# A change to a kernel

A Trainium2 kernel in Tile for eight cores. Each change is traced through the code before it is run; then its result is given, and at the end why.

## The inputs

From the reference program:

~~~python
D_MODEL = 1024
BATCH = 1
SEQ = 512
DEPTH = 2
HEAD_DIM = 64
N_HEADS = D_MODEL // HEAD_DIM
N_KV = 4
HPG = N_HEADS // N_KV
Q_WIDTH = N_HEADS * HEAD_DIM
KV_WIDTH = N_KV * HEAD_DIM
CMP_LEN = 32
CMP_STRIDE = 16
CMP_HIDDEN = 256
SLC_LEN = 64
N_SELECT = 16
NSA_WINDOW = 512
NSA_QBLK = 64
NSA_IN = Q_WIDTH + 6 * KV_WIDTH + 3 * N_HEADS
NSA_SPLITS = (Q_WIDTH, Q_WIDTH + KV_WIDTH, Q_WIDTH + 2 * KV_WIDTH, Q_WIDTH + 3 * KV_WIDTH,
              Q_WIDTH + 4 * KV_WIDTH, Q_WIDTH + 5 * KV_WIDTH, Q_WIDTH + 6 * KV_WIDTH)
SWA_WINDOW = 128
SWA_QBLK = 128
N_BUCKETS = 32
MAX_DISTANCE = 128
N_EXPERTS = 16
N_GROUPS = 4
EXPERTS_PER_GROUP = N_EXPERTS // N_GROUPS
TOP_K = 2
D_EXPERT = 256
N_A_LAYERS = max(1, DEPTH // 2)
N_B_LAYERS = DEPTH - N_A_LAYERS
ALPHA = (2.0 * DEPTH) ** 0.25
BETA = (8.0 * DEPTH) ** -0.25
LN_EPS = 1e-5
NEG = -1e30
ATTN_SCALE = HEAD_DIM ** -0.5
kernel_name = 'nsa_swa_sink_yoco_grouped_moe'
_drawn_inputs = setup_float32
def setup_float32(seed: int = 0) -> dict:
    key = jax.random.key(0)
    ks = jax.random.split(key, 24)
    D = D_MODEL
    nrm = lambda k, shape, s: jax.random.normal(k, shape, jnp.float32) * s
    return {
        'x': nrm(ks[0], (BATCH, SEQ, D), 1.0),
        'c': nrm(ks[1], (BATCH, D), 1.0),
        'nsa_w_in': nrm(ks[2], (N_A_LAYERS, D, NSA_IN), D ** -0.5),
        'cmp_k_w1': nrm(ks[3], (N_A_LAYERS, CMP_LEN * HEAD_DIM, CMP_HIDDEN), (CMP_LEN * HEAD_DIM) ** -0.5),
        'cmp_k_w2': nrm(ks[4], (N_A_LAYERS, CMP_HIDDEN, HEAD_DIM), CMP_HIDDEN ** -0.5),
        'cmp_v_w1': nrm(ks[5], (N_A_LAYERS, CMP_LEN * HEAD_DIM, CMP_HIDDEN), (CMP_LEN * HEAD_DIM) ** -0.5),
        'cmp_v_w2': nrm(ks[6], (N_A_LAYERS, CMP_HIDDEN, HEAD_DIM), CMP_HIDDEN ** -0.5),
        'cmp_k_pos': nrm(ks[7], (N_A_LAYERS, CMP_LEN, HEAD_DIM), 0.1),
        'cmp_v_pos': nrm(ks[8], (N_A_LAYERS, CMP_LEN, HEAD_DIM), 0.1),
        'nsa_w_out': nrm(ks[9], (N_A_LAYERS, Q_WIDTH, D), Q_WIDTH ** -0.5 * BETA),
        'swa_w_q': nrm(ks[10], (N_B_LAYERS, D, Q_WIDTH), D ** -0.5),
        'swa_sinks': nrm(ks[11], (N_B_LAYERS, N_HEADS), 0.5),
        'swa_w_out': nrm(ks[12], (N_B_LAYERS, Q_WIDTH, D), Q_WIDTH ** -0.5 * BETA),
        'shared_w_kv': nrm(ks[13], (D, 2 * KV_WIDTH), D ** -0.5),
        'rel_bias': nrm(ks[14], (N_BUCKETS, N_HEADS), 0.5),
        'router_w': nrm(ks[15], (D, N_EXPERTS), D ** -0.5),
        'router_b': nrm(ks[16], (N_EXPERTS,), 0.01),
        'moe_w_gate': nrm(ks[17], (DEPTH, N_EXPERTS, D, D_EXPERT), D ** -0.5),
        'moe_w_up': nrm(ks[18], (DEPTH, N_EXPERTS, D, D_EXPERT), D ** -0.5),
        'moe_w_down': nrm(ks[19], (DEPTH, N_EXPERTS, D_EXPERT, D), D_EXPERT ** -0.5 * BETA),
        'ada_w': nrm(ks[20], (DEPTH, D, 6 * D), 0.1 * D ** -0.5),
        'ada_b': nrm(ks[21], (DEPTH, 6 * D), 0.02),
        'ln_g': 1.0 + nrm(ks[22], (DEPTH, 2, D), 0.02),
        'ln_b': nrm(ks[23], (DEPTH, 2, D), 0.02),
    }
def setup_float32(seed=0):
    import zlib
    import numpy as np
    out = dict(_drawn_inputs(seed))
    spreads = {}
    factors = {'cmp_k_pos': 14.961, 'swa_sinks': 8.0}
    for name, (base, spread) in spreads.items():
        noise = np.random.default_rng([zlib.crc32(name.encode()), seed]).standard_normal(out[name].shape)
        drawn = base * np.exp(spread * noise) if base else spread * noise
        out[name] = __import__('jax').numpy.asarray(drawn.astype(out[name].dtype))
    for name, factor in factors.items():
        out[name] = (out[name] * factor).astype(out[name].dtype)
    return out
def setup_inputs():
    return {k: jnp.asarray(v).astype(jnp.bfloat16) for k, v in setup_float32(0).items()}
~~~

## The kernel

This version passes the check below. Parts that the changes do not touch are left out, as marked.

~~~python
import numpy as np
import ml_dtypes
import concourse.bass as bass
from concourse import mybir
BF = mybir.dt.bfloat16
F32 = mybir.dt.float32
ALU = mybir.AluOpType
ACT = mybir.ActivationFunctionType
AX = mybir.AxisListType
GROUPS = [list(range(8))]
ALPHA = 4.0 ** 0.25
LN_EPS = 1e-5
NEGV = -1e30
CORES = ("core_a", "core_b", "hbm")
def input_shard_spec():
    return {
        "c": (None, CORES),
        "ada_w": (None, CORES, None),
        "moe_w_gate": (None, CORES, None, None),
        "moe_w_up": (None, CORES, None, None),
        "moe_w_down": (None, CORES, None, None),
    }
def _bucket(d):
    d = np.asarray(d)
    df = np.maximum(d, 1).astype(np.float32)
    large = 16 + (np.log(df / np.float32(16)) / np.float32(np.log(128 / 16)) * np.float32(16)).astype(np.int32)
    large = np.minimum(large, 31)
    return np.where(d < 16, np.maximum(d, 0), large)
def _consts():
    bf = ml_dtypes.bfloat16
    eye = np.eye(128, dtype=np.float32)
    ident = np.concatenate([eye, eye[::-1]], axis=1).astype(bf)
    onehot = np.zeros((32, 512), np.float32)
    i = np.arange(512)
    onehot[_bucket(511 - i), i] = 1.0
    sel = np.zeros((16, 16, 128), np.float32)
    for e in range(16):
        sel[e, e, :] = 1.0
    mask1 = np.zeros((8, 192), np.float32)
    mask1[0, :128] = NEGV
    mask1[1, :64] = NEGV
    lower = np.zeros((4, 4, 4), np.float32)
    for a in range(4):
        for b in range(a):
            lower[:, a, b] = 1.0
    gw = np.array([4.0, 3.0, 2.0, 1.0], np.float32)
    small = np.concatenate([lower.reshape(1, 64), gw.reshape(1, 4)], axis=1)
    return {
        "ident": ident,
        "onehot": onehot.astype(bf),
        "sel": sel.reshape(16, 2048).astype(bf),
        "mask1": mask1.astype(bf),
        "small": small.astype(np.float32),
    }
def kernel(tc, ins, outs):
    _body(tc, ins, outs[0])
def _body(tc, ins, out, dbg=None):
    nc = tc.nc
    K = {k: nc.inline_tensor(v, name="k_" + k) for k, v in _consts().items()}
    pid = nc.partition_id()
    from contextlib import ExitStack
    with ExitStack() as es:
        W = es.enter_context(tc.sbuf_pool(name="w", bufs=1))
        S = es.enter_context(tc.sbuf_pool(name="s", bufs=1))
        T = es.enter_context(tc.sbuf_pool(name="t", bufs=2))
        PB = es.enter_context(tc.psum_pool(name="pb", bufs=4))
        PT_ = es.enter_context(tc.psum_pool(name="pt", bufs=3))
        PA = es.enter_context(tc.psum_pool(name="pa", bufs=1))
        DR = es.enter_context(tc.tile_pool(name="dr", bufs=1, space=bass.MemoryType.DRAM))
        def big(shape, dt=F32):
            return PB.tile(shape, dt, name="big", tag="big")
        def trp(shape, dt=BF):
            return PT_.tile(shape, dt, name="tr", tag="tr")
        sy = nc.sync
        ET = mybir.EngineType
        es.enter_context(tc.manual_schedule(engines={ET.SP, ET.PE, ET.Activation, ET.DVE}))
        sc_ = nc.scalar
        warm = S.tile([1, 1], F32, name="warm")
        nc.vector.memset(warm[:], 1.0)
        warm2 = S.tile([1, 1], F32, name="warm2")
        ident2 = S.tile([128, 256], BF, name="ident2")
        sc_.dma_start(out=ident2[:], in_=K["ident"][:, :])
        ident = ident2[:, 0:128]
        antij = ident2[:, 128:256]
        nc.scalar.activation(warm2[:], warm[:], ACT.Tanh)
        onehot = S.tile([32, 512], BF, name="onehot")
        sc_.dma_start(out=onehot[:], in_=K["onehot"][:, :])
        c_sb = S.tile([128, 1], BF, name="c_sb")
        sy.dma_start(out=c_sb[:], in_=ins["c"][:, :].rearrange("o p -> p o"), allow_slow_non_contiguous=True)
        ada_w = ins["ada_w"]
        ada0 = W.tile([128, 6144], BF, name="ada0", tag="ada")
        sy.dma_start(out=ada0[:, 0:2048], in_=ada_w[0, :, 0:2048])
        rb_w = S.tile([32, 18], BF, name="rb_w")
        sy.dma_start(out=rb_w[:, 0:16], in_=ins["rel_bias"][:, :])
        sy.dma_start(out=rb_w[:, 16:18], in_=ins["rel_bias"][:, bass.ds(pid * 2, 2)])
        x_sb = W.tile([128, 4, 1024], BF, name="x_sb", tag="x")
        xv = ins["x"][0, :, :].rearrange("(t p) d -> p t d", p=128)
        for t in range(2):
            sy.dma_start(out=x_sb[:, 2 * t:2 * t + 2, :], in_=xv[:, 2 * t:2 * t + 2, :])
        gid = pid // 2
        w_in = ins["nsa_w_in"]
        def wcols(start, n):
            return w_in[0, :, bass.ds(start, n)].rearrange("(k p) c -> p k c", p=128)
        w_q = W.tile([128, 8, 128], BF, name="w_q0")
        w_k = W.tile([128, 8, 2, 128], BF, name="w_k0")
        w_c = W.tile([128, 8, 128], BF, name="w_c0")
        w_v = W.tile([128, 8, 176], BF, name="w_v0")
        def kvcol(s):
            return 1024 + 256 * s + gid * 64
        ve = nc.vector
        qz = [S.tile([128, 512], BF, name=f"qz{h}") for h in range(2)]
        vp = S.tile([128, 4, 2, 192], BF, name="vp")
        vc = S.tile([64, 128], BF, name="vc")
        gk = S.tile([128, 2, 32], BF, name="gk")
        gv = S.tile([128, 2, 2, 32], BF, name="gv")
        vrow = S.tile([18, 1056], BF, name="vrow")
        ones = S.tile([128, 128], BF, name="ones")
        qd = S.tile([128, 8, 128], BF, name="qd")
        w1row = S.tile([16, 256], BF, name="w1row")
        ve.memset(vrow[:, 512:1056], NEGV)
        ve.memset(w1row[:], NEGV)
        ve.memset(qz[0][64:128, :], 0.0)
        ve.memset(qz[1][0:64, :], 0.0)
        ve.memset(vp[:, :, :, 0:64], 0.0)
        ve.memset(vp[:, :, :, 128:192], 0.0)
        cth = S.tile([128, 1], F32, name="cth")
        nc.scalar.activation(cth[:], c_sb[:], ACT.Tanh, scale=0.5)
        ct2 = S.tile([128, 1], F32, name="ct2")
        nc.vector.scalar_tensor_tensor(ct2[:], cth[:], 1.0, c_sb[:], ALU.add, ALU.mult)
        cond = S.tile([128, 1], BF, name="cond")
        nc.vector.tensor_scalar(cond[:], ct2[:], 0.5, None, ALU.mult)
        def ada_mm(ps, o, src, c0, c1):
            for ct in range(c0, c1):
                nc.tensor.matmul(ps[:, o + ct - c0:o + ct - c0 + 1], lhsT=src[:, ct * 128:(ct + 1) * 128],
                                 rhs=cond[:], start=True, stop=True, skip_group_check=True)
        def gather(*pairs, pat="R p f -> S p R f", how="repeat"):
            with tc.collective(replica_groups=GROUPS, shared_outs=[e for _, e in pairs], sems=len(pairs)) as cc:
                incs = [cc.remote_dma_broadcast_einops(e, m, remote_sem=cc.sems[i], **{how: pat}) for i, (m, e) in enumerate(pairs)]
                for i, (m, e) in enumerate(pairs):
                    cc.wait_inc(cc.sems[i], incs[i], acquire=[e])
        A2A = "R p S f -> S p R f"
        def keep_warm(n, acc=False):
            d = PA.tile([128, 512], F32, name="d", tag="acc") if acc else big([128, 512])
            for _ in range(n):
                nc.tensor.matmul(d[:], lhsT=ident, rhs=strip[0][:, 0:512], start=True, stop=True, skip_group_check=True)
        def table(func):
            nc.scalar.activation(warm2[:], warm[:], func)
        adps = PA.tile([128, 16], F32, name="adps", tag="acc")
        ada_mm(adps, 0, ada0, 0, 16)
        admA = S.tile([128, 16], F32, name="admA")
# ... lines 151 to 155 left out
        vdr = DR.tile([18, 1056], BF, name="vdr")
        w1dr = DR.tile([16, 256], BF, name="w1dr")
        par1 = S.tile([96, 128], BF, name="par1")
        sc_.dma_start(out=par1[:], in_=ins["ada_b"][:, :].rearrange("l (c p) -> (l c) p", p=128))
        sc_.dma_start(out=vdr[:], in_=vrow[:])
        adeA = S.tile([128, 8, 16], F32, name="adeA")
        dmz = DR.tile([1, 16], F32, name="dmz")
        sy.dma_start(out=dmz[:], in_=admA[0:1, :])
        gather((admA[:], adeA[:]))
        for kh in range(2):
            sy.dma_start(out=w_q[:, 4 * kh:4 * kh + 4, :], in_=wcols(pid * 128, 128)[:, 4 * kh:4 * kh + 4, :])
        sy.dma_start(out=w_k[:, :, 0, 0:64], in_=wcols(kvcol(2), 64))
        for b, s in ((0, 3), (1, 5)):
            sy.dma_start(out=w_v[:, :, b * 64:(b + 1) * 64], in_=wcols(kvcol(s), 64))
        sy.dma_start(out=w_v[:, :, 128:176], in_=w_in[0, :, 2560:2608].rearrange("(k p) c -> p k c", p=128))
        strip = [S.tile([128, 912], BF, name=f"strip{h}") for h in range(2)]
# ... lines 172 to 176 left out
        sy.dma_start(out=w_k[:, :, 1, 0:64], in_=wcols(kvcol(4), 64))
        w1 = W.tile([128, 32, 256], BF, name="w1", tag="w1")
        for b, nm in ((0, "cmp_k_w1"), (1, "cmp_v_w1")):
            sy.dma_start(out=w1[64 * b:64 * b + 64, :, :], in_=ins[nm][0, :, :].rearrange("(l d) h -> d l h", d=64))
        w2k = S.tile([128, 2, 128], BF, name="w2k")
        w2v = S.tile([128, 2, 64], BF, name="w2v")
        sy.dma_start(out=w2k[:, :, 0:64], in_=ins["cmp_k_w2"][0, :, :].rearrange("(m p) d -> p m d", p=128))
        sy.dma_start(out=w2v[:], in_=ins["cmp_v_w2"][0, :, :].rearrange("(m p) d -> p m d", p=128))
        sy.dma_start(out=ada0[:, 2048:6144], in_=ada_w[0, :, 2048:6144])
        xo_sb = S.tile([64, 1024], BF, name="xo_sb")
        sy.dma_start(out=xo_sb[:], in_=ins["x"][0, bass.ds(pid * 64, 64), :])
        wo = [W.tile([128, 8, 1024], BF, name="wo0", tag="wo")]
        wov = ins["nsa_w_out"][0, :, :].rearrange("(r p) n -> p r n", p=128)
        for h in range(4):
            sy.dma_start(out=wo[0][:, 2 * h:2 * h + 2, :], in_=wov[:, 2 * h:2 * h + 2, :])
        rw_b = S.tile([128, 8, 16], BF, name="rw_b")
        sy.dma_start(out=rw_b[:], in_=ins["router_w"][:, :].rearrange("(k p) e -> p k e", p=128))
        rbias_b = S.tile([64, 16], BF, name="rbias_b")
        sy.dma_start(out=rbias_b[:], in_=ins["router_b"][:].partition_broadcast(64))
        sel = S.tile([16, 256], BF, name="sel")
        sy.dma_start(out=sel[:], in_=K["sel"][:, bass.ds(pid * 256, 256)])
        small = S.tile([64, 68], F32, name="small")
        sy.dma_start(out=small[:], in_=K["small"][0, :].partition_broadcast(64))
        wg, wu, wd = {}, {}, {}
        def load_gu(l, e):
            wg[l, e] = W.tile([128, 8, 256], BF, name=f"wg{l}{e}", tag=f"wg{e}")
            wu[l, e] = W.tile([128, 8, 256], BF, name=f"wu{l}{e}", tag=f"wu{e}")
            sy.dma_start(out=wg[l, e][:], in_=ins["moe_w_gate"][l, e, :, :].rearrange("(k p) h -> p k h", p=128))
            sy.dma_start(out=wu[l, e][:], in_=ins["moe_w_up"][l, e, :, :].rearrange("(k p) h -> p k h", p=128))
        def load_d(l, es=(0, 1)):
            if l not in wd:
                wd[l] = W.tile([128, 2, 2, 1024], BF, name=f"wd{l}", tag="wd" if l == 0 else "ada")
            for e in es:
                sy.dma_start(out=wd[l][:, e], in_=ins["moe_w_down"][l, e, :, :].rearrange("(m p) n -> p m n", p=128))
        load_gu(0, 0)
        w_kv = W.tile([128, 8, 512], BF, name="w_kv", tag="x")
        ada1 = W.tile([128, 6144], BF, name="ada1", tag="ada")
        w_q1 = W.tile([128, 8, 1024], BF, name="w_q1", tag="w1")
        wq1v = ins["swa_w_q"][0, :, :].rearrange("(k p) c -> p k c", p=128)
        def load_wq1(h):
            sy.dma_start(out=w_q1[:, 2 * h:2 * h + 2, :], in_=wq1v[:, 2 * h:2 * h + 2, :])
        hT = W.tile([128, 8, 512], BF, name="hT", tag="hT")
# ... lines 219 to 226 left out
        parT = S.tile([128, 192], F32, name="parT")
# ... lines 228 to 232 left out
        adaT = S.tile([128, 96], F32, name="adaT")
        nc.vector.tensor_reduce(adaT[:, 0:16], adeA[:].rearrange("p r c -> p c r"), axis=AX.X, op=ALU.add)
        nc.vector.tensor_tensor(adaT[:, 0:16], adaT[:, 0:16], adab[:, 0:16], ALU.add)
        sc1 = S.tile([128, 8], F32, name="sc1")
# ... lines 237 to 244 left out
        par2 = S.tile([96, 128], BF, name="par2")
# ... lines 246 to 249 left out
        def proj(lhs_of_k):
            p = big([128, 512])
            for k in (0, 2, 1, 3, 4, 6, 5, 7):
                nc.tensor.matmul(p[:], lhsT=lhs_of_k(k), rhs=hT[:, k, :], start=(k == 0), stop=(k == 7))
            return p
# ... lines 255 to 263 left out
        kT = [S.tile([128, 512], BF, name=f"kT{b}") for b in range(2)]
        gth = S.tile([128, 4, 48], F32, name="gth")
        gsel = S.tile([128, 4, 3, 2], F32, name="gsel")
        def k_proj(b):
            pk = proj(lambda k: w_k[:, k, b, :])
            nc.scalar.copy(kT[b][:], pk[:])
        def v_proj(ts):
            for t in ts:
                pv = trp([128, 176], F32)
                for k in range(8):
                    nc.tensor.matmul(pv[:], lhsT=hT[:, k, t * 128:(t + 1) * 128], rhs=w_v[:, k, :], start=(k == 0), stop=(k == 7))
                nc.vector.tensor_copy(vp[:, t, :, 64:128], pv[:, 0:128].rearrange("p (b d) -> p b d", b=2))
                nc.scalar.activation(gth[:, t, :], pv[:, 128:176], ACT.Tanh, scale=0.5)
        def gates0():
            gview = gth[:].rearrange("p t (b h) -> p t b h", b=3)
            nc.vector.tensor_scalar(gsel[:], gview[:, :, :, bass.ds(pid * 2, 2)], 1.0, 0.5, ALU.add, ALU.mult)
        NK = [(qt + 1) * 128 for qt in range(4)]
        pe_, mx, sm, rs, ptT = {}, {}, {}, {}, {}
        po = PA.tile([128, 4, 128], F32, name="po", tag="acc")
        started = set()
        sps0 = {}
        def s_mm(qt, b):
            nk = NK[qt]
            per = 1 if nk > 256 else 2
            sps0[qt, b] = []
            for h0 in range(0, 2, per):
                sp = big([128, 512])
                sps0[qt, b].append(sp)
                for ii in range(per):
                    h = h0 + ii
                    o = sp[:, ii * nk:(ii + 1) * nk]
                    nc.tensor.matmul(o, lhsT=qz[h][:, qt * 128:(qt + 1) * 128], rhs=kT[b][:, 0:nk], start=True, stop=False, skip_group_check=True)
                    nc.tensor.matmul(o, lhsT=antij, rhs=strip[h][:, 384 - qt * 128:512], start=False, stop=True, skip_group_check=True)
        def s_sm(qt, b):
# ... lines 298 to 300 left out
            pe_[u] = T.tile([128, 2, 512], BF, name="pt", tag="pt", bufs=5)
            mx[u] = S.tile([128, 2], F32, name=f"mx{qt}{b}")
            sm[u] = S.tile([128, 2], F32, name=f"sm{qt}{b}")
# ... lines 304 to 309 left out
        def s_unit(qt, b):
            s_mm(qt, b)
            s_sm(qt, b)
        def n_unit(qt, b, pool=False):
            u = qt, b
            nk = NK[qt]
            rs[u] = S.tile([128, 2], F32, name=f"rs{qt}{b}")
            nc.vector.reciprocal(rs[u][:], sm[u][:])
            nc.vector.tensor_tensor(rs[u][:], rs[u][:], gsel[:, qt, 1 + b, :], ALU.mult)
            if pool:
                nc.gpsimd.tensor_tensor(pe_[u][:, :, 0:nk], pe_[u][:, :, 0:nk], rs[u][:].unsqueeze(2).to_broadcast([128, 2, nk]), ALU.mult)
                return
            for h in range(2):
                nc.vector.tensor_scalar(pe_[u][:, h, 0:nk], pe_[u][:, h, 0:nk], rs[u][:, h:h + 1], None, ALU.mult)
        def tp_unit(qts, b, eng):
# ... lines 325 to 331 left out
            t = T.tile([128, 8, 128], BF, name="ptT", tag="ptT", bufs=4)
            if eng == "a":
                nc.scalar.copy(t[:, 0:o], tp[:, 0:o])
            else:
                nc.vector.tensor_copy(t[:, 0:o], tp[:, 0:o])
# ... lines 337 to 340 left out
        def pv_unit(qt, b):
            for h in range(2):
                for kb in range(qt + 1):
                    lv = vp[:, kb, b, 64:192] if h == 0 else vp[:, kb, b, 0:128]
                    nc.tensor.matmul(po[:, qt, :], lhsT=lv, rhs=ptT[qt, b][:, h * (qt + 1) + kb, :], start=(qt not in started), stop=False, skip_group_check=True)
                    started.add(qt)
        pcm = []
        def c_part(j):
            if j == 0:
                pcm.extend(trp([128, 2, 32], F32) for _ in range(2))
            m, lh = j // 2, j % 2
            for l in range(16 * lh, 16 * lh + 16):
                for b in range(2):
                    nc.tensor.matmul(pcm[b][:, m, 0:31], lhsT=w1[64 * b:64 * b + 64, l, m * 128:(m + 1) * 128],
                                     rhs=kblk[64 * b:64 * b + 64, l, 0:31], start=(l == 0), stop=(l == 31),
                                     skip_group_check=True)
        nc.tensor.matmul(po[:].rearrange("p t q -> p (t q)"), lhsT=ident[64:128, :], rhs=qz[0][64:128, :], start=True, stop=False, skip_group_check=True)
        started.update(range(4))
        pq = proj(lambda k: w_q[:, k, :])
        nc.scalar.mul(qz[0][0:64, :], pq[0:64, :], 0.125)
        nc.vector.tensor_scalar(qz[1][64:128, :], pq[64:128, :], 0.125, None, ALU.mult)
        k_proj(0)
        v_proj((0, 1))
# ... lines 364 to 371 left out
        kblk = S.tile([128, 32, 32], BF, name="kblk")
        for lh in range(2):
            nc.vector.tensor_tensor(
                kblk[:, 16 * lh:16 * lh + 16, 0:31],
                pc[:, :].rearrange("p (n l) -> p l n", l=16)[:, :, lh:lh + 31],
                posT[:, 16 * lh:16 * lh + 16].unsqueeze(2).to_broadcast([128, 16, 31]), ALU.add)
        s_unit(1, 0)
        s_unit(0, 0)
# ... lines 380 to 390 left out
        sy.dma_start(out=w_kv[:], in_=ins["shared_w_kv"][:, :].rearrange("(k p) c -> p k c", p=128))
        load_wq1(0)
        pcx = [p[:, :, 0:31] for p in pcm]
        g1_ = S.tile([128, 2, 2, 31], F32, name="g1_")
# ... lines 395 to 408 left out
        kcmp = S.tile([128, 32], BF, name="kcmp")
# ... lines 410 to 424 left out
        for qt in range(4):
            for h in range(2):
                nc.tensor.matmul(psc[:, qt, h, :], lhsT=qz[h][:, qt * 128:(qt + 1) * 128], rhs=kcmp[:], start=True, stop=False, skip_group_check=True)
                x0 = 415 - qt * 128
                nc.tensor.matmul(psc[:, qt, h, :], lhsT=antij, rhs=strip[h][:, x0:x0 + 497:16], start=False, stop=True, skip_group_check=True)
# ... lines 430 to 432 left out
        mxc = S.tile([128, 8], F32, name="mxc")
        nc.vector.tensor_reduce(mxc[:], pscv, axis=AX.X, op=ALU.max)
        nc.vector.tensor_scalar(mxc[:], mxc[:], -1e29, None, ALU.max)
        pcs = S.tile([128, 8, 32], F32, name="pcs")
        nc.vector.tensor_tensor(pcs[:], pscv, mxc[:].unsqueeze(2).to_broadcast([128, 8, 32]), ALU.subtract)
        nc.scalar.activation(pcs[:], pcs[:], ACT.Exp)
        pv_unit(1, 0)
# ... lines 440 to 446 left out
        smc = S.tile([128, 8], F32, name="smc")
# ... lines 448 to 451 left out
        pcb = S.tile([128, 8, 32], BF, name="pcb")
        nc.vector.tensor_tensor(pcb[:], pcs[:], smc[:].unsqueeze(2).to_broadcast([128, 8, 32]), ALU.mult)
        tp_unit((1, 0), 1, "v")
        pv_unit(2, 1)
# ... lines 456 to 458 left out
        pct = S.tile([64, 4, 128], BF, name="pct")
        nc.scalar.copy(pct[:], ptc[:])
        pv_unit(1, 1)
        pv_unit(0, 1)
        keep_warm(1)
        nc.tensor.matmul(po[:].rearrange("p t q -> p (t q)"), lhsT=vc[:], rhs=pct[:].rearrange("p t q -> p (t q)"), start=False, stop=False, skip_group_check=True)
        osend = S.tile([128, 512], BF, name="osend", tag="osend")
        pof = po[:].rearrange("p t q -> p (t q)")
        nc.scalar.copy(osend[:], pof)
        adps2 = trp([128, 32], F32)
        ada_mm(adps2, 0, ada0, 16, 48)
        admB = S.tile([128, 32], F32, name="admB")
        nc.vector.tensor_copy(admB[:], adps2[:])
        adeB = S.tile([128, 8, 32], F32, name="adeB", tag="ade")
        orecv = S.tile([128, 8, 64], BF, name="orecv")
        lna = S.tile([128, 64], F32, name="lna")
        nc.vector.tensor_scalar(lna[:], parT[:, 96:160], ALPHA, None, ALU.mult)
        xr0 = S.tile([128, 8, 64], F32, name="xr0", tag="xa")
# ... lines 477 to 480 left out
        rwf = S.tile([128, 8, 16], F32, name="rwf")
        nc.vector.tensor_copy(rwf[:], rw_b[:])
        rbf = S.tile([64, 16], F32, name="rbf")
        nc.vector.tensor_copy(rbf[:], rbias_b[:])
        keep_warm(5)
        table(ACT.Abs_reciprocal_sqrt)
        with tc.collective(replica_groups=GROUPS, shared_outs=[orecv[:], adeB[:]], sems=2) as cc:
            i0 = cc.remote_dma_broadcast_einops(orecv[:], osend[:].rearrange("p (s f) -> p s f", s=8), remote_sem=cc.sems[0], rearrange=A2A)
            i1 = cc.remote_dma_broadcast_einops(adeB[:], admB[:], remote_sem=cc.sems[1], repeat="R p f -> S p R f")
            cc.wait_inc(cc.sems[0], i0, acquire=[orecv[:]])
            cc.wait_inc(cc.sems[1], i1, acquire=[adeB[:]])
        dmy = DR.tile([4, 64], BF, name="dmy")
        sy.dma_start(out=dmy[0:1, :], in_=orecv[0:1, 0, :])
        load_gu(0, 1)
        load_d(0, (0,))
        def acol(l, comp):
            return adaT[:, l * 48 + comp * 8:l * 48 + comp * 8 + 8]
        def col3(ap, n=8):
            return ap.unsqueeze(2).to_broadcast([128, n, 64])
        def mid3(ap, n=8):
            return ap.unsqueeze(1).to_broadcast([128, n, 64])
        gcol = {}
        gb = {}
        def fold(l, comp):
            g1 = S.tile([128, 8], F32, name=f"g1_{l}{comp}")
            nc.vector.tensor_scalar(g1[:], acol(l, comp), 1.0, None, ALU.add)
            gcol[l, comp] = g1
        def foldgb(l, s, lm, sh, sc):
            sc1_ = S.tile([128, 8], F32, name=f"sc1_{l}{s}")
            Gt = S.tile([128, 8], F32, name=f"G_{l}{s}")
            Bt = S.tile([128, 8], F32, name=f"B_{l}{s}")
            gb[l, s] = (Gt, Bt)
            o = (l * 2 + s) * 8
            nc.vector.tensor_scalar(sc1_[:], acol(lm, sc), 1.0, None, ALU.add)
            nc.vector.tensor_tensor(Gt[:], lng[:, o:o + 8], sc1_[:], ALU.mult)
            nc.vector.tensor_tensor(Bt[:], lnb[:, o:o + 8], sc1_[:], ALU.mult)
            nc.vector.tensor_tensor(Bt[:], Bt[:], acol(lm, sh), ALU.add)
        dg = {}
        def diag(key, G, tag):
            d = W.tile([128, 8, 128], BF, name=f"dg_{key}", tag=tag) if isinstance(tag, str) else tag
            d = d[:] if isinstance(tag, str) else d
            nc.gpsimd.tensor_tensor(d, ident.unsqueeze(1).to_broadcast([128, 8, 128]), G.unsqueeze(2).to_broadcast([128, 8, 128]), ALU.mult)
            dg[key] = d
        nc.vector.tensor_reduce(adaT[:, 16:24], adeB[:, :, 0:8].rearrange("p r c -> p c r"), axis=AX.X, op=ALU.add)
# ... lines 525 to 530 left out
        fold(0, 5)
        def scaled(hp, d, zz, nmu, cs=range(8)):
            for c in cs:
                nc.tensor.matmul(hp[:, c, :], lhsT=d[:, c, :], rhs=zz[:, 0, c, :], start=False, stop=False, skip_group_check=True)
        def centred(hp, d, nmu):
            for c in range(8):
                nc.tensor.matmul(hp[:, c, :], lhsT=d[:, c, :], rhs=nmu[:], start=False, stop=False, skip_group_check=True)
        def clear(hp):
            nc.tensor.matmul(hp[:].rearrange("p a t -> p (a t)"), lhsT=ident[64:128, :], rhs=qz[0][64:128, :], start=True, stop=False, skip_group_check=True)
        def ln_a(l, s, y, xr, groups, keys, pre=None):
            g1 = gcol[l, 2 if s == 0 else 5]
            z = S.tile([128, 8, 64], F32, name="z", tag="z")
            zz = S.tile([128, 2, 8, 64], BF, name="zz", tag="zz")
# ... lines 544 to 546 left out
            def stats(a, b):
                for c in range(a, b):
                    for i in range(2):
                        nc.tensor.matmul(st[i][:], lhsT=ones[:], rhs=zz[:, i, c, :], start=(c == 0), stop=(c == 7))
            for gi, (a, b) in enumerate(groups):
# ... lines 552 to 555 left out
                elif l == 0 and s == 0:
                    nc.scalar.copy(zz[:, 0, a:b], z[:, a:b])
                else:
                    nc.gpsimd.tensor_copy(zz[:, 0, a:b], z[:, a:b])
# ... lines 560 to 564 left out
            mu2 = T.tile([128, 64], F32, name="mu2", tag="mu2")
            nc.scalar.square(mu2[:], st[0][:])
            nmu = T.tile([128, 64], BF, name="nmu", tag="nmu")
# ... lines 568 to 575 left out
            var = T.tile([128, 64], F32, name="var", tag="var")
            nc.vector.scalar_tensor_tensor(var[:], st[1][:], LN_EPS, mu2[:], ALU.add, ALU.subtract)
            nc.vector.tensor_scalar(var[:], var[:], LN_EPS, None, ALU.max)
            rstd = T.tile([128, 64], F32, name="rstd", tag="rstd")
            nc.scalar.activation(rstd[:], var[:], ACT.Abs_reciprocal_sqrt)
            mu = T.tile([128, 64], F32, name="mu", tag="mu")
            nc.scalar.copy(mu[:], st[0][:])
            return z, mu, rstd, hps
        def norm_p(dst, hp, rstd, B, steps, after=None):
            h = S.tile([128, 8, 64], F32, name="hn", tag="h32")
            for op, eng, a, b in steps:
                if op == "m":
                    eng.tensor_tensor(h[:, a:b], hp[:, a:b], mid3(rstd[:], b - a), ALU.mult)
                else:
                    eng.tensor_tensor(dst[:, a:b], h[:, a:b], col3(B[:, a:b], b - a), ALU.add)
                    if after:
                        after(a, b)
        EARLY = (("m", nc.vector, 0, 2), ("m", nc.vector, 2, 4), ("a", nc.vector, 0, 2), ("a", nc.vector, 2, 4), ("m", nc.vector, 4, 8), ("a", nc.vector, 4, 8))
        BOTH = (("m", nc.vector, 0, 4), ("a", nc.gpsimd, 0, 4), ("m", nc.vector, 4, 8), ("a", nc.vector, 4, 8))
        def affine(dst, xn, G, B, eng):
            eng.tensor_tensor(dst[:], xn[:], col3(G), ALU.mult)
            eng.tensor_tensor(dst[:], dst[:], col3(B), ALU.add)
        def affine_b(dst, xn, G, B):
            for c in range(8):
                if c % 2 == 0:
                    nc.scalar.activation(dst[:, c, :], xn[:, c, :], ACT.Identity, bias=B[:, c:c + 1], scale=G[:, c:c + 1])
                else:
                    nc.vector.tensor_scalar(dst[:, c, :], xn[:, c, :], G[:, c:c + 1], B[:, c:c + 1], ALU.mult, ALU.add)
        def lncols(l, s):
            o = (l * 2 + s) * 8
            return lng[:, o:o + 8], lnb[:, o:o + 8]
        def lncols_a(l, s):
            o = (l * 2 + s) * 8
            return lna[:, o:o + 8], lna[:, 32 + o:32 + o + 8]
        def out_proj(l, oT):
            y = [trp([128, 4, 64], F32) for _ in range(2)]
            for dc in range(8):
                for r in range(8):
                    nc.tensor.matmul(y[dc // 4][:, dc % 4, :], lhsT=wo[l][:, r, dc * 128:(dc + 1) * 128], rhs=oT[:, r, :],
                                     start=(r == 0), stop=(r == 7), skip_group_check=True)
            return y
        def moe(l, y, xin, xr, keys, after_h=None, after_g=None, early=None, mid=None, end=None):
            hb = S.tile([128, 8, 64], BF, name="hb", tag="hb")
            hall = S.tile([128, 8, 8, 64], BF, name=f"hall{l}", tag="hall")
            z, mu, rstd, (hp,) = ln_a(l, 0, y, xin, [(0, 4), (4, 6), (6, 8)], [f"f{l}"])
            G, B = gb[l, 0]
            table(ACT.Exp)
            norm_p(hb, hp, rstd, B, EARLY)
            keep_warm(9)
            PCS = ((0, 2), (2, 4), (4, 8))
            gather(*[(hb[:, a:b, :].rearrange("p c t -> p (c t)"), hall[:, :, a:b, :].rearrange("p r c t -> p r (c t)")) for a, b in PCS])
            nc.vector.tensor_tensor(z[:], z[:], mid3(mu[:]), ALU.subtract)
            nc.vector.tensor_tensor(z[:], z[:], mid3(rstd[:]), ALU.mult)
            h32 = S.tile([128, 8, 64], F32, name="h32", tag="h32")
            nc.vector.tensor_tensor(h32[:], z[:], col3(G[:]), ALU.mult)
            nc.vector.tensor_tensor(h32[:], h32[:], col3(B[:]), ALU.add)
            xn = z
            def gu(pp, w, m, k):
                nc.tensor.matmul(pp[:], lhsT=w[:, k, m * 128:(m + 1) * 128], rhs=hall[:, :, k, :], start=(k == 0), stop=(k == 7))
            p0 = [[big([128, 512]) for _ in range(2)] for m in range(2)]
            def e0(pc, m, i):
                for k in range(*PCS[pc]):
                    gu(p0[m][i], (wg, wu)[i][l, 0], m, k)
# ... lines 639 to 641 left out
            lg = PA.tile([64, 16], F32, name="lg", tag="acc")
# ... lines 643 to 649 left out
            sg_ = T.tile([64, 16], F32, name="r_s", tag="r_s")
# ... lines 651 to 653 left out
            sb = T.tile([64, 16], F32, name="r_sb", tag="r_sb")
            nc.vector.tensor_tensor(sb[:], sg_[:], rbf[:], ALU.add)
            sb3 = sb[:].rearrange("p (g i) -> p g i", g=4)
            sj = sb3.unsqueeze(2).to_broadcast([64, 4, 4, 4])
            si = sb3.unsqueeze(3).to_broadcast([64, 4, 4, 4])
            gt = T.tile([64, 4, 4, 4], F32, name="r_gt", tag="r_gt")
            eq = T.tile([64, 4, 4, 4], F32, name="r_eq", tag="r_eq")
# ... lines 661 to 664 left out
            rk = T.tile([64, 4, 4], F32, name="r_rk", tag="r_rk")
            nc.vector.tensor_reduce(rk[:], gt[:], axis=AX.X, op=ALU.add)
            nc.vector.tensor_scalar(rk[:], rk[:], 1.5, None, ALU.is_lt)
            t4 = T.tile([64, 4, 4], F32, name="r_t4", tag="r_t4")
            nc.vector.tensor_tensor(t4[:], rk[:], sb3, ALU.mult)
            gs = T.tile([64, 4], F32, name="r_gs", tag="r_gs")
            nc.vector.tensor_reduce(gs[:], t4[:], axis=AX.X, op=ALU.add)
            gm = T.tile([64, 2], F32, name="r_gm", tag="r_gm")
# ... lines 673 to 675 left out
            nc.vector.tensor_scalar(gs[:], gs[:], gm[:, 1:2], None, ALU.is_equal)
            nc.vector.tensor_tensor(rk[:], rk[:], gs[:].unsqueeze(2).to_broadcast([64, 4, 4]), ALU.mult)
            nc.vector.tensor_tensor(t4[:], rk[:], sg_[:].rearrange("p (g i) -> p g i", g=4), ALU.mult)
            tot = T.tile([64, 1], F32, name="r_tot", tag="r_tot")
            nc.vector.tensor_reduce(tot[:], t4[:].rearrange("p g i -> p (g i)"), axis=AX.X, op=ALU.add)
            nc.vector.reciprocal(tot[:], tot[:])
            gte = T.tile([64, 16], BF, name="r_g", tag="r_g")
            nc.vector.tensor_scalar(gte[:], t4[:].rearrange("p g i -> p (g i)"), tot[:], 0.5, ALU.mult, ALU.mult)
            he = S.tile([128, 2, 2, 512], BF, name=f"he{l}", tag="he")
            gB = S.tile([128, 2, 512], BF, name=f"gB{l}", tag="gB")
            def act_(e, m, pg, pu):
                sgl = T.tile([128, 512], F32, name="sgl", tag="pt", bufs=5)
                nc.scalar.activation(sgl[:], pg[:], ACT.Tanh, scale=0.5)
                nc.vector.scalar_tensor_tensor(sgl[:], sgl[:], 1.0, pg[:], ALU.add, ALU.mult)
                if e:
                    nc.vector.tensor_tensor(sgl[:], sgl[:], gB[:, 1, :], ALU.mult)
                nc.vector.tensor_tensor(he[:, e, m, :], sgl[:], pu[:], ALU.mult)
            gall = S.tile([16, 8, 64], BF, name=f"gall{l}", tag="gall")
            for m in range(2):
                for i in range(2):
                    e0(2, m, i)
                    if (m, i) == (1, 0):
                        gtp = PA.tile([16, 64], BF, name="gtp", tag="acc")
                        nc.tensor.transpose(gtp[:], gte[:], ident[0:64, 0:64])
                        gT = T.tile([16, 64], BF, name="gT", tag="gT")
                        nc.vector.tensor_copy(gT[:], gtp[:])
                        gather((gT[:], gall[:]), *(early() if early else ()))
                        if after_g:
                            after_g(gall)
# ... lines 705 to 709 left out
            for m in range(2):
# ... lines 711 to 714 left out
                if m == 0:
                    for e in range(2):
                        gp = trp([128, 512], F32)
                        nc.tensor.matmul(gp[:], lhsT=sel[:, e * 128:(e + 1) * 128], rhs=gall[:].rearrange("p r t -> p (r t)"), start=True, stop=True)
                        nc.scalar.copy(gB[:, e, :], gp[:])
                    for m2 in range(2):
                        nc.vector.tensor_tensor(he[:, 0, m2, :], he[:, 0, m2, :], gB[:, 0, :], ALU.mult)
                act_(1, m, *pp)
            NP = 4
            y = [trp([128, 4, 64], F32) for _ in range(2)]
            rcv = [S.tile([128, 8, 2, 64], BF, name=f"rcv{l}{i}", tag=f"rcv{i}") for i in range(NP)]
            pds = {}
            def down(dc, js):
                if dc not in pds:
                    pds[dc] = trp([128, 512], F32) if dc == 2 else big([128, 512])
                for j in js:
                    nc.tensor.matmul(pds[dc][:], lhsT=wd[l][:, j // 2, j % 2, dc * 128:(dc + 1) * 128], rhs=he[:, j // 2, j % 2, :],
                                     start=(j == 0), stop=(j == 3))
            def ysum(p):
                for r in range(8):
                    nc.tensor.matmul(y[p // 2][:, 2 * (p % 2):2 * (p % 2) + 2, :], lhsT=ident, rhs=rcv[p][:, r], start=(r == 0), stop=(r == 7), skip_group_check=True)
# ... lines 736 to 738 left out
            with tc.collective(replica_groups=GROUPS, shared_outs=flat, sems=NP) as cc:
                inc = {}
                for p in range(NP):
                    snd = S.tile([128, 8, 2, 64], BF, name=f"snd{l}{p}", tag=f"snd{p}")
                    for dd in range(2):
                        dc = 2 * p + dd
                        if dc == 7:
                            for hh in range(2):
                                pd = big([128, 256])
                                for j in range(4):
                                    nc.tensor.matmul(pd[:], lhsT=wd[l][:, j // 2, j % 2, dc * 128:(dc + 1) * 128], rhs=he[:, j // 2, j % 2, 256 * hh:256 * hh + 256],
                                                     start=(j == 0), stop=(j == 3))
                                (nc.scalar.copy, nc.vector.tensor_copy)[hh](snd[:, 4 * hh:4 * hh + 4, dd, :], pd[:].rearrange("p (s t) -> p s t", s=4))
                            continue
                        down(dc, (3,) if dc < 3 else (0, 1, 2, 3))
                        pdv = pds[dc][:].rearrange("p (s t) -> p s t", s=8)
                        if dd == 0:
                            nc.scalar.copy(snd[:, :, dd, :], pdv)
                        else:
                            nc.vector.tensor_copy(snd[:, :, dd, :], pdv)
                    inc[p] = cc.remote_dma_broadcast_einops(flat[p], snd[:].rearrange("p s a t -> p s (a t)"), remote_sem=cc.sems[p], rearrange=A2A)
                    if p:
                        cc.wait_inc(cc.sems[p - 1], inc[p - 1], acquire=[flat[p - 1]])
                cc.wait_inc(cc.sems[NP - 1], inc[NP - 1], acquire=[flat[NP - 1]])
            table(ACT.Abs_reciprocal_sqrt)
            if end:
# ... lines 765 to 768 left out
            def pre(gi, stats, a, b):
                if gi == 1:
                    ysum(3)
                stats(a, b)
            return ln_a(l, 1, y, xr, [(0, 4), (4, 6), (6, 8)], keys, pre)
        y = out_proj(0, orecv)
        wo.append(W.tile([128, 8, 1024], BF, name="wo1", tag="wo"))
        wov1 = ins["swa_w_out"][0, :, :].rearrange("(r p) n -> p r n", p=128)
        b1 = S.tile([128, 8, 194], BF, name="b1")
        sink_b = S.tile([128, 8], BF, name="sink_b")
        mask1 = S.tile([128, 192], BF, name="mask1")
        def load_b1():
            wa = w1dr[:]
            for jr in range(2):
                sy.dma_start(out=b1[64 * jr:64 * jr + 64, :, 0:192],
                             in_=bass.AP(wa.tensor, wa.offset + (1 - jr) * 256, [[1, 64], [512, 8], [1, 192]]))
            for jj in range(2):
                sy.dma_start(
                    out=sink_b[64 * jj:64 * jj + 64, :],
                    in_=ins["swa_sinks"][0, :].rearrange("(t j) -> j t", j=2)[1 - jj].partition_broadcast(64),
                    allow_slow_non_contiguous=True)
            sy.dma_start(out=mask1[:], in_=K["mask1"][bass.ds(pid, 1), :].squeeze(0).partition_broadcast(128))
        def load_wo1(h):
            sy.dma_start(out=wo[1][:, 2 * h:2 * h + 2, :], in_=wov1[:, 2 * h:2 * h + 2, :])
        def after_h0(hall):
            sy.dma_start(out=dmy[1:2, :], in_=hall[0:1, 0, 4, :])
            for h in range(2):
                sy.dma_start(out=ada1[:, 3072 * h:3072 * h + 3072], in_=ada_w[1, :, 3072 * h:3072 * h + 3072])
            load_d(0, (1,))
        def after_g0(gall):
            sy.dma_start(out=dmy[1:2, 0:64], in_=gall[0:1, 0, :])
            load_b1()
            for h in range(1, 4):
                load_wq1(h)
            load_wo1(0)
            load_wo1(1)
        def after_moe0(rcv):
            kv_bufs()
        admC = S.tile([128, 48], F32, name="admC")
        adeC = S.tile([128, 8, 48], F32, name="adeC", tag="ade")
        def early0():
            adps3 = trp([128, 48], F32)
            ada_mm(adps3, 0, ada1, 0, 48)
            nc.vector.tensor_copy(admC[:], adps3[:])
            return ((admC[:], adeC[:]),)
        def mid0():
# ... lines 815 to 819 left out
            foldgb(1, 0, 1, 3, 4)
            nc.gpsimd.tensor_tensor(b1[:, :, 0:192], b1[:, :, 0:192], mask1[:].unsqueeze(1).to_broadcast([128, 8, 192]), ALU.add)
            nc.gpsimd.tensor_copy(b1[:, :, 192:193], sink_b[:].unsqueeze(2))
            dkq = W.tile([128, 2, 8, 128], BF, name="dkq", tag="hT")
            diag("k", lncols(0, 1)[0], dkq[:, 0])
            diag("q", gb[0, 1][0][:], dkq[:, 1])
            diag("f1", gb[1, 0][0][:], "dgA")
        xr1 = S.tile([128, 8, 64], F32, name="xr1", tag="xb")
        kvt = {}
        def kv_bufs():
            kvt["k"] = S.tile([128, 10, 128], BF, name="kall", tag="hall")
            kvt["v"] = S.tile([64, 10, 256], BF, name="vall", tag="he")
        z, mu, rstd, (hpk, hpq) = moe(0, y, xr0, xr1, ["k", "q"], after_h0, after_g0, early0, mid0, after_moe0)
        kall, vall = kvt["k"], kvt["v"]
        pk1 = PA.tile([128, 2, 64], F32, name="pk1", tag="acc")
# ... lines 835 to 838 left out
        x2b = S.tile([128, 8, 64], BF, name="x2b", tag="xb16")
        norm_p(x2b, hpk, rstd, lncols(0, 1)[1], BOTH)
        table(ACT.Exp)
        for gp in range(2):
# ... lines 843 to 846 left out
        hqb = S.tile([128, 8, 64], BF, name="hqb", tag="hb")
        norm_p(hqb, hpq, rstd, gb[0, 1][1], BOTH)
        nc.vector.tensor_tensor(z[:], z[:], mid3(mu[:]), ALU.subtract)
        ksend = S.tile([128, 128], BF, name="ksend")
        nc.scalar.copy(ksend[:], pk1[:].rearrange("p a t -> p (a t)"))
        vsend = S.tile([64, 256], BF, name="vsend")
        nc.scalar.copy(vsend[:], pv1[:])
        nc.vector.memset(kall[:, 0:2, :], 0.0)
        nc.vector.memset(vall[:, 0:2, :], 0.0)
        gather((ksend[:], kall[:, 2:10, :]), (vsend[:], vall[:, 2:10, :]))
        sy.dma_start(out=dmy[3:4, :], in_=vall[0:1, 2, 0:64])
        load_wo1(2)
# ... lines 859 to 861 left out
        xr2 = S.tile([128, 8, 64], F32, name="xr2", tag="xa")
# ... lines 863 to 868 left out
        kl = S.tile([128, 4, 3, 64], BF, name="kl")
        klv = kl[:].rearrange("p (a b) s t -> p b a s t", b=2)
        kav = kall[:].rearrange("p r (a t) -> p a r t", a=2)
        for gp in range(2):
            for u in range(2):
                nc.vector.tensor_copy(klv[64 * u:64 * u + 64, gp], kav[64 * gp:64 * gp + 64, :, bass.ds(pid, 3), :])
        nc.scalar.mul(qd[0:64, 4:8, 0:64], pqs[1][0:64], 0.125)
        nc.scalar.mul(qd[64:128, 4:8, 64:128], pqs[1][64:128], 0.125)
        vlA = S.tile([128, 256], BF, name="vlA")
        vlB = S.tile([64, 256], BF, name="vlB")
        nmx1 = S.tile([128, 8], F32, name="nmx1")
        sm1 = S.tile([128, 8], F32, name="sm1")
        p1 = W.tile([128, 8, 194], BF, name="p1", tag="hT")
        pT1_ = W.tile([128, 2, 8, 128], BF, name="pT1", tag="x")
        pTA = pT1_[:, 0]
        pTB = pT1_[0:64, 1]
        for ti in range(8):
            nc.tensor.matmul(sps[ti // 2][:, ti % 2, 0:192], lhsT=qd[:, ti, :], rhs=kl[:, ti // 2].rearrange("p s t -> p (s t)"), start=False, stop=True, skip_group_check=True)
        keep_warm(4, True)
        def mx1(half):
            t2 = slice(2 * half, 2 * half + 2)
            nc.vector.tensor_reduce(nmx1[:, t2], sps[half][:, :, 0:193], axis=AX.X, op=ALU.max, negate=True)
            for ii in range(2):
                ti = half * 2 + ii
                nc.scalar.activation(p1[:, ti, 0:193], sps[half][:, ii, 0:193], ACT.Exp, bias=nmx1[:, ti:ti + 1], accum_out=sm1[:, ti:ti + 1])
        tps = {}
        def nx(half):
            t2 = slice(2 * half, 2 * half + 2)
            nc.vector.reciprocal(sm1[:, t2], sm1[:, t2])
            pr = half // 2
            if half % 2 == 0:
                tps[pr] = trp([128, 4, 128]), trp([64, 4, 128])
            tis = 2 * half, 2 * half + 1
            for ti in tis:
                nc.vector.tensor_scalar(p1[:, ti, 0:192], p1[:, ti, 0:192], sm1[:, ti:ti + 1], None, ALU.mult)
            for ti in tis:
                nc.tensor.transpose(tps[pr][0][:, ti % 4, :], p1[:, ti, 0:128], ident)
            for ti in tis:
                nc.tensor.transpose(tps[pr][1][:, ti % 4, :], p1[:, ti, 128:192], ident)
        o1 = S.tile([128, 8, 64], BF, name="o1")
        def ev(pr):
            nc.vector.tensor_copy(pTA[:, 4 * pr:4 * pr + 4, :], tps[pr][0][:])
            nc.scalar.copy(pTB[:, 4 * pr:4 * pr + 4, :], tps[pr][1][:])
        def pv1_(c4):
            po = PA.tile([128, 4, 64], F32, name="po1", tag="acc")
            nc.tensor.matmul(po[:].rearrange("p a t -> p (a t)"), lhsT=ident[64:128, :], rhs=qz[0][64:128, 0:256], start=True, stop=False, skip_group_check=True)
            for v, pT in ((vlA, pTA), (vlB, pTB)):
                for u in range(2):
                    for cc_ in range(4):
                        ti = c4 * 4 + cc_
                        g = ti // 2
                        nc.tensor.matmul(po[64 * u:64 * u + 64, cc_, :], lhsT=v[:, g * 64:g * 64 + 64], rhs=pT[:, ti, 64 * u:64 * u + 64], start=False, stop=False, skip_group_check=True)
            if c4 == 0:
                nc.scalar.copy(o1[:, 0:4, :], po[:])
            else:
                nc.vector.tensor_copy(o1[:, 4:8, :], po[:])
        yo = [big([128, 4, 64]) for _ in range(2)]
        def oproj(c4):
            if c4 == 0:
                for t in yo:
                    nc.tensor.matmul(t[:].rearrange("p a t -> p (a t)"), lhsT=ident[64:128, :], rhs=qz[0][64:128, 0:256], start=True, stop=False, skip_group_check=True)
            for dc in range(8):
                for r in range(4 * c4, 4 * c4 + 4):
                    nc.tensor.matmul(yo[dc // 4][:, dc % 4, :], lhsT=wo[1][:, r, dc * 128:(dc + 1) * 128], rhs=o1[:, r, :], start=False, stop=False, skip_group_check=True)
        mx1(0)
        mx1(1)
        mx1(2)
        nc.gpsimd.tensor_copy(vlA[0:64, :], vall[:, bass.ds(pid, 1), :].rearrange("p o n -> p (o n)"))
        nc.gpsimd.tensor_copy(vlA[64:128, :], vall[:, bass.ds(pid + 1, 1), :].rearrange("p o n -> p (o n)"))
        nc.gpsimd.tensor_copy(vlB[:], vall[:, bass.ds(pid + 2, 1), :].rearrange("p o n -> p (o n)"))
        lnc = S.tile([128, 16], F32, name="lnc")
        for i, col in enumerate(lncols_a(0, 1)):
            nc.vector.tensor_copy(lnc[:, 8 * i:8 * i + 8], col)
        nc.gpsimd.tensor_tensor(xr2[:], z[:], col3(lnc[:, 0:8]), ALU.mult)
        nc.gpsimd.tensor_tensor(xr2[:], xr2[:], mid3(rstd[:]), ALU.mult)
        nc.gpsimd.tensor_tensor(xr2[:], xr2[:], col3(lnc[:, 8:16]), ALU.add)
        nx(0)
        keep_warm(2, True)
        mx1(3)
        nx(1)
        nx(2)
        ev(0)
        keep_warm(1, True)
        pv1_(0)
        nx(3)
        ev(1)
        table(ACT.Abs_reciprocal_sqrt)
        oproj(0)
        pv1_(1)
        oproj(1)
        y = yo
        xr3 = S.tile([128, 8, 64], F32, name="xr3", tag="xb")
        def after_h1(hall):
            sy.dma_start(out=dmy[1:2, :], in_=hall[0:1, 0, 4, :])
            load_d(1)
        diag("o", lncols(1, 1)[0], "hT")
        z, mu, rstd, (hp,) = moe(1, y, xr2, xr3, ["o"], after_h=after_h1)
        x4b = S.tile([128, 8, 64], BF, name="x4b", tag="xb16")
        osh = S.tile([64, 1024], BF, name="osh", tag="osend")
        oall = W.tile([64, 8, 1024], BF, name="oall", tag="w1")
        def out_part(a, b):
            po = trp([64, (b - a) * 128])
            for c in range(a, b):
                nc.tensor.transpose(po[:, (c - a) * 128:(c - a + 1) * 128], x4b[:, c, :], ident)
            if a == 4:
                nc.vector.tensor_copy(osh[:, a * 128:b * 128], po[:])
            else:
                nc.scalar.copy(osh[:, a * 128:b * 128], po[:])
        norm_p(x4b, hp, rstd, lncols(1, 1)[1], EARLY, out_part)
        gather(*[(osh[:, 512 * hh:512 * hh + 512], oall[:, :, 512 * hh:512 * hh + 512]) for hh in range(2)])
        for hh in range(2):
            (sy, sc_)[hh].dma_start(out=out[0, :, 512 * hh:512 * hh + 512].rearrange("(r t) d -> t r d", r=8), in_=oall[:, :, 512 * hh:512 * hh + 512])
~~~

## The check

Each version is built for the chip and then run in the instruction-level simulator with its race detector on. The run must end, and the outputs must be finite and agree with the reference within bounds. A version can fail by a data race, a semaphore race, a deadlock, NaN or inf, wrong values, a read of memory that it has not written, or a refusal by the build. The simulator fills memory that was never written with NaN and refuses most reads of bytes that still belong to an earlier tile. Tile gives a tile its slot at its first write; tiles of one tag take their slots in the order in which the code first writes them, while other ready work may be reordered; a deadlock over slots is found when the kernel is built.

## Change 1, to the kernel above

~~~diff
--- before.py
+++ after.py
@@ -2,6 +2,7 @@
 import ml_dtypes
 import concourse.bass as bass
 from concourse import mybir
+from concourse.libnrt import PhysicalAddress, get_dma_mask_from_physical, logical_to_physical_core_id
 BF = mybir.dt.bfloat16
 F32 = mybir.dt.float32
 ALU = mybir.AluOpType
@@ -958,23 +959,38 @@
         oproj(1)
         y = yo
         xr3 = S.tile([128, 8, 64], F32, name="xr3", tag="xb")
+        oall = W.tile([64, 4, 8, 256], BF, name="oall", tag="w1")
         def after_h1(hall):
             sy.dma_start(out=dmy[1:2, :], in_=hall[0:1, 0, 4, :])
             load_d(1)
+            for q in range(4):
+                sy.dma_start(out=oall[:, q], in_=qz[0][64:128, 0:256].unsqueeze(1).to_broadcast([64, 8, 256]))
         diag("o", lncols(1, 1)[0], "hT")
         z, mu, rstd, (hp,) = moe(1, y, xr2, xr3, ["o"], after_h=after_h1)
         x4b = S.tile([128, 8, 64], BF, name="x4b", tag="xb16")
-        osh = S.tile([64, 1024], BF, name="osh", tag="osend")
-        oall = W.tile([64, 8, 1024], BF, name="oall", tag="w1")
+        osh_ = S.tile([64, 4, 256], BF, name="osh", tag="osend")
+        osh = [osh_[:, q] for q in range(4)]
         def out_part(a, b):
             po = trp([64, (b - a) * 128])
             for c in range(a, b):
                 nc.tensor.transpose(po[:, (c - a) * 128:(c - a + 1) * 128], x4b[:, c, :], ident)
-            if a == 4:
-                nc.vector.tensor_copy(osh[:, a * 128:b * 128], po[:])
+            if b == 8:
+                nc.vector.tensor_copy(osh[a // 2], po[:])
             else:
-                nc.scalar.copy(osh[:, a * 128:b * 128], po[:])
-        norm_p(x4b, hp, rstd, lncols(1, 1)[1], EARLY, out_part)
-        gather(*[(osh[:, 512 * hh:512 * hh + 512], oall[:, :, 512 * hh:512 * hh + 512]) for hh in range(2)])
-        for hh in range(2):
-            (sy, sc_)[hh].dma_start(out=out[0, :, 512 * hh:512 * hh + 512].rearrange("(r t) d -> t r d", r=8), in_=oall[:, :, 512 * hh:512 * hh + 512])
+                nc.scalar.copy(osh[a // 2], po[:])
+        LAST = tuple((op, nc.vector, 2 * q, 2 * q + 2) for op, q in (("m", 0), ("m", 1), ("a", 0), ("m", 2), ("a", 1), ("m", 3), ("a", 2), ("a", 3)))
+        norm_p(x4b, hp, rstd, lncols(1, 1)[1], LAST, out_part)
+        with tc.collective(replica_groups=GROUPS, shared_outs=[oall[:, q] for q in range(4)], sems=4) as cc:
+            for arm in tc.SwitchCoreId([mybir.EngineType.Pool], n=512):
+                node = arm.node_id_4
+                r = arm.logical % 8
+                chip = [logical_to_physical_core_id(arm.logical - r + i, node, trn_type="TRN2") for i in range(8)]
+                masks = [get_dma_mask_from_physical(p, chip[0]) for p in chip]
+                dst = PhysicalAddress.from_phys(chip[0], node_id=node)
+                for q in range(4):
+                    cc.remote_dma(oall[:, q, r, :], osh[q], remote_sem=cc.sems[q], pid=dst.pnc, routing_id=dst.rid, dma_engine_mask=masks[r])
+                if r == 0:
+                    for q in range(4):
+                        cc.wait_inc(cc.sems[q], sum(bin(m).count("1") for m in masks), acquire=[oall[:, q]])
+        for q in range(4):
+            (sy, sc_)[q % 2].dma_start(out=out[0, :, 256 * q:256 * q + 256].rearrange("(r t) d -> t r d", r=8), in_=oall[:, q])
~~~

### Trace

1. The hunks in order.
 - The import adds `PhysicalAddress`, `get_dma_mask_from_physical` and `logical_to_physical_core_id`.
 - `oall` becomes [64, 4, 8, 256] BF, still in `W` under tag `w1`. It is now created before `moe(1, ...)`.
 - `after_h1` gains four DMAs on the sync queue that copy `qz[0][64:128, 0:256]`, repeated 8 times, into `oall[:, q]`.
 - `osh` becomes one tile [64, 4, 256] under tag `osend`, with four views.
 - `out_part` runs once per quarter. `LAST` replaces `EARLY` in the final `norm_p`.
 - The final `gather` of two pieces to all cores becomes a collective with four semaphores. Inside `SwitchCoreId` each core sends four pieces to `chip[0]` only, and only the arm with r == 0 waits.
 - The output DMAs go from two of 512 columns to four of 256, alternating sync and scalar queues.

2. Does `oall` still fit its slot, and is the slot free at the earlier first write? One partition of `oall` takes 4*8*256*2 = 16384 bytes. `w1` took 32*256*2 = 16384, and `w_q1` took 8*1024*2 = 16384. The tag does not grow. First writes in code order are `w1`, then `w_q1` (`load_wq1(0)`), then `oall` in `after_h1`. The readers of `w_q1` make the layer 1 query projection that feeds `pqs`, on left-out lines before `qd` is filled. The printed `nc.scalar.mul(qd[0:64, 4:8, 0:64], pqs[1][0:64], 0.125)` comes well before `moe(1, ...)`. The fill waits for those reads, and none of them depends on the fill, so no cycle over the slot forms.

3. Is the source of the fill zero and still alive? `ve.memset(qz[0][64:128, :], 0.0)` writes it. The later write `nc.scalar.mul(qz[0][0:64, :], pq[0:64, :], 0.125)` touches only partitions 0 to 63. `qz` sits in `S` under its own name. `oproj` uses the same half in layer 1 as the zero operand, so it is never handed on. The source view is 64 partitions by 8 by 256, the destination `oall[:, q]` has the same shape, and both are BF. Repeating a source is legal by the Trainium skill's DMA page, which says "A source may repeat (a broadcast)". Both access patterns have partitions in dim 0. For q = 0, 1 and 3 the destinations start at 0, 4096 and 12288 bytes and do not overlap. The fill leaves no unwritten byte in `oall` on any core.

4. Are the quarters right? `LAST` expands to m(0,2), m(2,4), a(0,2), m(4,6), a(2,4), m(6,8), a(4,6), a(6,8). Each a follows the m of the same columns: m(0,2) is first and a(0,2) third, while m(6,8) is sixth and a(6,8) eighth. `norm_p` reads `hp[:, a:b]`, writes `h[:, a:b]` and `dst[:, a:b]`, then calls `out_part(a, b)`. For (0,2) `po` is [64, 256] BF, two transposes of [128, 64] fill columns 0 to 255, and `osh[0]` receives them by scalar. For (4,6) the index is 2, by scalar. For (6,8) it is 3, and `b == 8` selects vector. Every quarter is written once before it is sent.

5. Can the `tr` tag lock up with four rounds instead of three? The pool has three slots, each one 2 KiB bank; 256 BF take 512 bytes. Each `po` is released by the single copy after its transposes, and that copy stands before the next call in program order on its engine. The fourth `po` can need the first's slot, whose reader is the scalar copy of quarter 0, already queued. If `hp` holds a `tr` slot (its allocation is left out), two slots still rotate. The old code also made three rounds beside whatever `hp` held. `y` of the MoE is last read in `ln_a`, before `norm_p` begins. No wait points backwards.

6. Is a PSUM bank touched by two engines at once? Each `po` is its own tile, hence its own bank. Its copy depends on its transposes. The transposes write contiguous even runs of 128 two-byte elements at offsets 0 and 256 bytes, which suits the pairwise write that the Trainium skill's PSUM page describes.

7. Are sender and receiver slices consistent? Sender r writes `oall[:, q, r, :]`, [64, 256], from `osh[q]`, [64, 256]. With r = 0, q = 0 the offset in a partition is 0. With r = 3, q = 2 it is (2*8+3)*512 = 9728 bytes. With r = 7, q = 3 it is (31)*512 = 15872, ending at 16384. The 32 regions are disjoint. The output view for q has shape [t, r, d] = [64, 8, 256], matching `oall[:, q]`. Row r*64+t belongs to core r, as `ins["x"][0, bass.ds(pid * 64, 64), :]` sets it. This rests on `arm.logical % 8` agreeing with `pid`, which holds where eight consecutive logical cores form the group.

8. Is the semaphore arithmetic right? Quarter q uses `cc.sems[q]` alone. Source i sends one DMA per q with `masks[i]`, so core 0 should receive one increment per bit of that mask. The wait is the sum over all eight masks, the core's own included, since r = 0 sends to itself too. The mask is computed from the same pair in sender and receiver: in arm r it is `get_dma_mask_from_physical(chip[r], chip[0])`. The threshold is the full total, so no subset of increments can meet it early. It agrees with the Trainium skill's rule that only the full count means the data landed. That `remote_dma` increments exactly once per mask bit cannot be settled from these lines.

9. Can the zero fill on core 0 land after a remote write? Local fills run on the sync queue, and peers write the same bytes. `shared_outs=[oall[:, q] for q in range(4)]` declares those bytes to the collective, and peers wait for a collective's ready signal. That signal depends on earlier local accesses of the declared outputs, the four fills among them. The fill is also issued behind the first MoE gather, long before the last collective.

10. Are the output reads ordered on core 0? `acquire=[oall[:, q]]` stands after the wait inside the r == 0 arm on Pool, and the Switch is scheduled as one unit. The output DMAs read `oall` after it, so they depend on the acquire. On cores 1 to 7 no remote write lands in `oall`, and the reads follow the local fill through the ordinary tile dependency.

11. What do cores 1 to 7 put in `out`? They wait for nothing, receive nothing and write the zeros of step 3. Before the change every core wrote the full result. If the check compares every core's copy, seven copies are wrong. If it takes the replicated output from the first core, the result is whole. The printed code does not say which. The explicit zero fill serves only those seven cores: without it their output DMAs would read unwritten bytes. It keeps their output finite and their reads legal, which fits an output taken from core 0.

12. Could a core hang, or `osh` be overwritten in flight? Cores other than 0 send; core 0 waits for sends that no core withholds. `osend` has no later tile, so its source bytes stay. Arms for 512 cores with four sends each add about 2048 Pool DMA instructions to the program, of which one arm executes. No printed limit is reached.

13. Weighing. Slot, shapes, quarter order, semaphore totals and fill order close. The riskiest new access is the remote write into core 0's filled `oall`, closed by `shared_outs` together with the full-sum `wait_inc`. The remaining risk is the zeros on cores 1 to 7, which would give wrong values if all copies are compared, and after it the count per mask. The forecast is that the version passes, with wrong values as the main alternative.

Verdict before the run: it passes the check (chance of passing: 66 in 100).

### Result

The version passed the check.

## Why change 1 passed

A near version read memory that it had not written, or went out of bounds:

~~~text
concourse.bass_interp.WorkerFailure: Worker process crashed during simulation: 5 (exit code 1), 6 (exit code 1)
Worker 5 raised RuntimeError: Attempt to read data for sbuf tensor oall_2308 (id: 254) accessed memory that's potentially conflicting with
- w_q1_245 (line 215, id: 49)
(The other workers' errors are in this exception's `raised`, and on stderr.)
~~~

From that version to this one:

~~~diff
--- before.py
+++ after.py
@@ -960,7 +960,10 @@
         y = yo
         xr3 = S.tile([128, 8, 64], F32, name="xr3", tag="xb")
+        oall = W.tile([64, 4, 8, 256], BF, name="oall", tag="w1")
         def after_h1(hall):
             sy.dma_start(out=dmy[1:2, :], in_=hall[0:1, 0, 4, :])
             load_d(1)
+            for q in range(4):
+                sy.dma_start(out=oall[:, q], in_=qz[0][64:128, 0:256].unsqueeze(1).to_broadcast([64, 8, 256]))
         diag("o", lncols(1, 1)[0], "hT")
         z, mu, rstd, (hp,) = moe(1, y, xr2, xr3, ["o"], after_h=after_h1)
@@ -968,5 +971,4 @@
         osh_ = S.tile([64, 4, 256], BF, name="osh", tag="osend")
         osh = [osh_[:, q] for q in range(4)]
-        oall = W.tile([64, 4, 8, 256], BF, name="oall", tag="w1")
         def out_part(a, b):
             po = trp([64, (b - a) * 128])
~~~

The likeliest break was the output DMA on cores 1 to 7. Every send goes to `chip[0]`, so no peer writes `oall` there, yet all eight cores run `dma_start(out=out[...], in_=oall[:, q])`. The line that keeps those reads legal is the fill in `after_h1`, `sy.dma_start(out=oall[:, q], in_=qz[0][64:128, 0:256]...)`: four DMAs of 4096 bytes per partition, the whole 16384-byte tile, on every core. Their source is zero by `ve.memset(qz[0][64:128, :], 0.0)`.

The near version lacked these lines and created `oall` only after the MoE. Worker 5 then stopped while reading `oall`, in memory "potentially conflicting with" `w_q1`, the earlier tile of tag `w1`. Workers 5 and 6 are the two named as crashed; that the other non-zero cores share the fault follows from the code. The rule comes from the simulator: most reads of bytes still belonging to an earlier tile are refused, here that of the output DMA. The fill gives `oall` its slot by a local write, behind the uses of `w_q1`.

On core 0 the fill is followed by the remote writes. `acquire=[oall[:, q]]` makes the output DMA wait for quarter q's full count. On a chip the near version would probably store stale bytes from cores 1 to 7; not run.

The trace in hindsight. Steps 3 and 11 decided it: the fill covers every byte, and "without it their output DMAs would read unwritten bytes" is the near version's fault.

Step 10 is false in "acquire=[oall[:, q]] stands after the wait inside the r == 0 arm on Pool": `wait_inc` executes nothing by default; later uses of the acquired buffer wait. Step 1 is false for the same reason in "only the arm with r == 0 waits": that arm only announces the count. Step 11 is false in "They wait for nothing": on cores 1 to 7 a dependent after the join waits for the largest announced count, to which the join pads.

Step 5 guessed at the left-out allocation of `hp` and reads of `y`; step 9 at what the ready signal waits for; step 7 at the core grouping. The pass settles for the simulator that zeros on seven cores are accepted, and that the count per mask bit fits.

To carry over. When an all-core gather becomes a send to one core, check on every other core who writes the receive tile before code that all cores still run reads it, above all when its slot held an earlier tile.
